# A change to a kernel

A Trainium2 kernel in Tile. Each change is traced through the code before it is run; then its result is given, and at the end why.

## The inputs

From the reference program:

~~~python
D_MODEL = 2048
BATCH = 1
SEQ = 256
DEPTH = 1
DEC_BATCH = 8
DEC_SEQ = 8
PAST_LEN = 1024
PAGE_SIZE = 128
D_CONV = D_MODEL // 2
CONV_WIDTH = 3
HEAD_DIM = 64
N_HEADS = (D_MODEL // 2) // HEAD_DIM
N_KV_HEADS = N_HEADS // 4
GROUP = N_HEADS // N_KV_HEADS
D_ATTN = N_HEADS * HEAD_DIM
D_KV = N_KV_HEADS * HEAD_DIM
WINDOW = 128
NUM_BUCKETS = 32
MAX_DISTANCE = 128
D_FF = -(-8 * D_MODEL // (3 * 256)) * 256
EPS = 1e-6
SPLIT_SIZES = (D_CONV, D_CONV, D_CONV, D_ATTN, D_KV, D_KV, D_MODEL, D_MODEL)
D_IN_PROJ = 3 * D_CONV + D_ATTN + 2 * D_KV + 2 * D_MODEL
kernel_name = 'hybrid_shortconv_swa_sink_decoder_step'
_drawn_inputs = setup_inputs
def setup_inputs(seed: int = 0) -> dict:
    key = jax.random.key(seed)
    ks = jax.random.split(key, 20)
    f32 = jnp.float32
    wc = min(WINDOW, PAST_LEN)
    def nrm(k, shape, scale):
        return jax.random.normal(k, shape, f32) * scale
    return {
        'x_prompt': nrm(ks[0], (BATCH, SEQ, D_MODEL), 1.0),
        'x_sample': nrm(ks[1], (DEC_BATCH, DEC_SEQ, D_MODEL), 1.0),
        'cache_k': nrm(ks[2], (DEPTH, DEC_BATCH, wc, N_KV_HEADS, HEAD_DIM), 1.0),
        'cache_v': nrm(ks[3], (DEPTH, DEC_BATCH, wc, N_KV_HEADS, HEAD_DIM), 1.0),
        'state_conv': nrm(ks[4], (DEPTH, DEC_BATCH, CONV_WIDTH - 1, D_CONV), 1.0),
        'rel_bias': nrm(ks[5], (NUM_BUCKETS, N_HEADS), 0.5),
        'w_in': nrm(ks[6], (DEPTH, D_MODEL, D_IN_PROJ), D_MODEL ** -0.5),
        'w_conv': nrm(ks[7], (DEPTH, CONV_WIDTH, D_CONV), CONV_WIDTH ** -0.5),
        'w_conv_out': nrm(ks[8], (DEPTH, D_CONV, D_MODEL), D_CONV ** -0.5),
        'sinks': nrm(ks[9], (DEPTH, N_HEADS), 0.5),
        'w_attn_out': nrm(ks[10], (DEPTH, D_ATTN, D_MODEL), D_ATTN ** -0.5),
        'w_o': nrm(ks[11], (DEPTH, D_MODEL, D_MODEL), D_MODEL ** -0.5),
        'g_mix': 1.0 + nrm(ks[12], (DEPTH, D_MODEL), 0.02),
        'g_ffn': 1.0 + nrm(ks[13], (DEPTH, D_MODEL), 0.02),
        'w_gate': nrm(ks[14], (DEPTH, D_MODEL, D_FF), D_MODEL ** -0.5),
        'w_up': nrm(ks[15], (DEPTH, D_MODEL, D_FF), D_MODEL ** -0.5),
        'w_down': nrm(ks[16], (DEPTH, D_FF, D_MODEL), D_FF ** -0.5),
        'g_final': 1.0 + nrm(ks[17], (D_MODEL,), 0.02),
    }
def setup_inputs(seed=0):
    import zlib
    import numpy as np
    out = dict(_drawn_inputs(seed))
    spreads = {}
    factors = {'sinks': 8.0, 'g_ffn': 4.149, 'g_final': 2.825}
    for name, (base, spread) in spreads.items():
        noise = np.random.default_rng([zlib.crc32(name.encode()), seed]).standard_normal(out[name].shape)
        drawn = base * np.exp(spread * noise) if base else spread * noise
        out[name] = __import__('jax').numpy.asarray(drawn.astype(out[name].dtype))
    for name, factor in factors.items():
        out[name] = (out[name] * factor).astype(out[name].dtype)
    return out
~~~

## The kernel

This version passes the check below. Parts that the changes do not touch are left out, as marked.

~~~python
import math
from contextlib import ExitStack
import concourse.bass as bass
import concourse.tile as tile
from concourse import mybir
from concourse._compat import with_exitstack
F32 = mybir.dt.float32
F32R = mybir.dt.float32r
AF = mybir.ActivationFunctionType
ALU = mybir.AluOpType
AX = mybir.AxisListType
PSUM = bass.MemoryType.PSUM
D = 2048
TP, NB, TS = 256, 8, 8
T = TP + NB * TS
DC = 1024
NH, NKV, HD, GRP = 16, 4, 64, 4
DKV = NKV * HD
WIN = 128
NBK = 32
FF = 5632
EPS = 1e-6
NEG = -1.0e30
P = 128
KC = D // P
CW = 256
KT = 4
O_B, O_C, O_H, O_Q = 0, DC, 2 * DC, 3 * DC
O_GC = O_Q + NH * HD
O_GA = O_GC + D
EL = 384
VX = 16 + KC * T
LAG = 3
VW = 16
E0 = D - 512
TR = T - P
NS = 5
JS = T // NS
NP = 8
JT = T // NP
JR = P // NP
JM = 2 * JT - JR
XB = [1] * 4 + [2] * 6
LEAD_X, LEAD_C, LEAD_A, LEAD_M, LEAD_F, LEAD_L = 16, 8, 8, 24, 56, 36
LEAD_W = 4
TOK = [(0, 128), (128, 128), (256, 64)]
@with_exitstack
def hybrid_layer(ctx: ExitStack, tc: tile.TileContext, a: dict, o: list):
    nc = tc.nc
    y_0, y_r, nk_p, nv_p, nk_s, nv_s, ncv = o
    w_in, w_kv, w_co, w_ao, w_o, w_g, w_u, w_d = (
        a[n] for n in ("w_in", "w_kv", "w_conv_out", "w_attn_out", "w_o", "w_gate", "w_up", "w_down")
    )
    cst = ctx.enter_context(tc.tile_pool(name="cst", bufs=1))
    wp = ctx.enter_context(tc.tile_pool(name="wp", bufs=3))
    wk = ctx.enter_context(tc.tile_pool(name="wk", bufs=2))
    acc = ctx.enter_context(tc.tile_pool(name="acc", bufs=4, space=PSUM))
    aux_p = ExitStack()
    aux = [aux_p.enter_context(tc.tile_pool(name="aux", bufs=4, space=PSUM))]
    dr = ctx.enter_context(tc.tile_pool(name="dr", bufs=1, space=bass.MemoryType.DRAM))
    def ps_acc(name):
        return acc.tile([P, 512], F32, tag="acc", name=name)
    def ps_aux(name):
        return aux[0].tile([P, 512], F32, tag="aux", name=name)
    uid = [0]
    def u(s):
        uid[0] += 1
        return f"{s}_{uid[0]}"
    def after(*marks):
        es = ExitStack()
        for m in marks:
            es.enter_context(tc.issue_after(m.ins))
        return es
    UL = TP + 2 + NB * (TS + 2)
    def tmp(tag, name):
        return wk.tile([P, UL], F32, tag=tag, name=u(name))
    def raw_tile():
        return wp.tile([P, KT, CW], F32, tag="wraw", name=u("wraw"), bufs=4)
    def placed(ap):
        return ap.rearrange("p (s j) -> p s j", s=NP)
    def turns(ap):
        return ap.rearrange("p s (i b) -> p i s b", b=4)
    def fives(ap):
        return ap.rearrange("p (s j) -> p s j", s=NS)
    def rows_in(flat, lead, step, at):
        def row(k):
            return fives(flat[:, lead:lead + NS * step])[:, :, at(k):at(k) + JS]
        return row
    def row_tiles(pool, names, n, lead, tags=None):
        step = n * JS + 16
        size = -(-(lead + NS * step) // JS) * JS
        tiles = [pool.tile([P, size], F32R, tag=t, name=n_) for n_, t in zip(names, tags or names)]
        return [rows_in(t, lead, step, lambda k: k * JS) for t in tiles]
    def part_tiles():
        hi = wp.tile([P, KT, CW], F32R, tag="whi", name=u("whi"), bufs=3)
        lo = wp.tile([P, KT, CW], F32R, tag="wlo", name=u("wlo"), bufs=3)
        return hi, lo
    def split_to(hi, lo, src):
        last["hi"] = nc.scalar.activation(hi, src, AF.Copy)
        last["lo"] = nc.vector.tensor_sub(lo, src, hi.bitcast(F32))
    def load_cols(w, k0, n, c0, behind=()):
        raw = raw_tile()
        mark["load"] = nc.sync.dma_start(raw[:, :n, :], w[c0 // CW, :, k0:k0 + n, :])
        hi, lo = part_tiles()
        with after(*behind):
            split_to(hi[:, :n, :], lo[:, :n, :], raw[:, :n, :])
        return hi, lo
    mark = {}
    side_work = [None]
    pending = []
    last = {}
    def tick():
        if side_work[0] is not None:
            with after(*last.values()):
                next(side_work[0], None)
    def passes(order, end):
        seq, low = [], []
        for k, c in order:
            if end and low and low[-1][1] != c:
                seq, low = seq + low, []
            seq += [(k, c, 0), (k, c, 1)]
            low.append((k, c, 2))
            if len(low) > LAG:
                seq.append(low.pop(0))
        return seq + low
    def in_turn(order, wide):
        groups = [[kc for kc in order if kc[1] // wide == g] for g in range(4 // wide)]
        return [(k, c, m) for g in groups for m in range(3) for k, c in g]
    def down_parts():
        tiles = (wp.tile([P, KT * CW + 64], F32R, tag=t, name=u(t), bufs=3) for t in ("whi", "wlo"))
        return [t[:, LEAD_W:LEAD_W + KT * CW].rearrange("p (k n) -> p k n", k=2) for t in tiles]
    def product(load, nk, xh, xl, name, tiles=None, loaded=None):
        ps = [ps_acc(u(name)) for _ in range(2)]
        k0 = 0
        for n in tiles or [min(KT, nk - k) for k in range(0, nk, KT)]:
            hi, lo = load(k0, n)
            if loaded:
                loaded()
            order = [(k, c) for k in range(n) for c in range(2)]
            if k0 + n == nk:
                order.sort(key=lambda kc: kc[1])
            for k, c, i in passes(order, k0 + n == nk):
                kc = k0 + k
                w, x = ((hi, xh), (hi, xl), (lo, xh))[i]
                last["mm"] = nc.tensor.matmul(
                    turns(fives(ps[c][:, :T])), w[:, k, c * P:(c + 1) * P], turns(x(kc)),
                    start=(kc == 0 and i == 0), stop=(kc == nk - 1 and i == 2),
                )
            k0 += n
            while pending:
                with after(last["lo"], last["mm"]):
                    pending.pop(0)()
            tick()
        return ps
    def two_parts(src, tags=("ta", "tb")):
        n = src.shape[-1]
        hi, lo = (wk.tile([P, UL], F32R, tag=t, name=u("part"))[:, :n] for t in tags)
        nc.scalar.activation(hi, src, AF.Copy)
        nc.vector.tensor_sub(lo, src, hi.bitcast(F32))
        return hi, lo
    def nudge(rows, weights, n=T):
        x, w = (bass.AP(r.tensor, r.offset, [list(r.ap[0]), [1, m]]) for r, m in ((rows(0), n), (weights(0), P)))
        nc.tensor.matmul(ps_aux(u("nudge"))[:, :n], w, x, start=True, stop=True)
    def over_partitions(out, parts):
        for i, x in enumerate(parts):
            nc.tensor.matmul(out, ones_r, x, start=i == 0, stop=i == 1)
    def flip(ap):
        *rest, (step, n) = ap.ap
        return bass.AP(ap.tensor, ap.offset + (n - 1) * step, [*rest, (-step, n)])
    ident = cst.tile([P, P], F32, name="ident")
    ones = cst.tile([P, 1], F32, name="ones")
    ones_r = cst.tile([P, P], F32R, name="ones_r")
    nc.vector.memset(ones, 1.0)
    nc.vector.tensor_copy(ones_r, ones.to_broadcast([P, P]))
    st_sb = cst.tile([P, 8, 2 * NB], F32, name="st_sb")
    sink_bc = cst.tile([P, NH], F32, name="sink_bc")
    nsink = cst.tile([P, NH], F32, name="nsink")
    sink_s = cst.tile([P, 1], F32, name="sink_s")
    bias_s = cst.tile([P, WIN + TS], F32, name="bias_s")
    blk = cst.tile([64, NB], F32, name="blk")
    rb = cst.tile([P, T], F32, name="rb")
    rbsq = cst.tile([P, T], F32, name="rbsq")
    def rstd_of(ss, shape, name, pool, out=None):
        v = pool.tile(shape, F32, tag=f"rs_v{shape[1]}", name=u(name))
        nc.vector.tensor_scalar(v, ss, 1.0 / D, EPS, op0=ALU.mult, op1=ALU.add)
        return inv_root(v, shape, name, pool, out)
    def inv_root(v, shape, name, pool, out=None):
        s = pool.tile(shape, F32, tag=f"rs_s{shape[1]}", name=u(name))
        r = pool.tile(shape, F32, tag=f"rs_r{shape[1]}", name=u(name))
        last["root"] = nc.scalar.activation(s, v, AF.Sqrt)
        nc.vector.reciprocal(r, s)
        nc.vector.scalar_tensor_tensor(s, r, -0.5, r, op0=ALU.mult, op1=ALU.mult)
        nc.vector.tensor_mul(s, s, v)
        out = r if out is None else out
        last["inv"] = nc.vector.scalar_tensor_tensor(out, s, 1.5, r, op0=ALU.add, op1=ALU.mult)
        return out
    def sum_root(ss, shape, name, pool):
        v, s, r = (pool.tile(shape, F32, name=name + x) for x in "vsr")
        nc.scalar.activation(s, ss, AF.Sqrt, bias=eps, scale=1.0 / D)
        nc.scalar.activation(v, ss, AF.Identity, bias=eps, scale=1.0 / D)
        nc.vector.reciprocal(r, s)
        nc.vector.scalar_tensor_tensor(s, r, -0.5, r, op0=ALU.mult, op1=ALU.mult)
        nc.vector.tensor_mul(s, s, v)
        nc.vector.scalar_tensor_tensor(r, s, 1.5, r, op0=ALU.add, op1=ALU.mult)
        return r
    xp = ctx.enter_context(tc.tile_pool(name="xp", bufs=1))
    xh, xl = row_tiles(xp, ("xh_t", "xl_t"), KC, LEAD_X, ("xh", "xl"))
    xv = xp.tile([P, VX + 56], F32, name="xv")
    g_mix, g_ffn, wcv, g_fin = xv[:, 0:VW], xv[:, VX:VX + 16], xv[:, VX + 16:VX + 40], xv[:, VX + 40:]
    hT = xv[:, VW:VX].rearrange("p (k t) -> p k t", k=KC)
    e_scr = dr.tile([NH, EL], F32, name="e_scr")
    def in_pair(c0, name, **kw):
        return product(lambda k0, n: load_cols(w_in, k0, n, c0), KC, xh, xl, name, **kw)
    zp = ExitStack()
    zz = zp.enter_context(tc.tile_pool(name="zz", bufs=1, side="right"))
    qs = zz.tile([P, 2, NB, GRP * TS], F32, name="qs")
    kT = zz.tile([P, 2, T], F32, name="kT")
    vT = zz.tile([P, 2, T], F32, name="vT")
    vn = [zz.tile([P, DKV], F32, name=f"vn{t}") for t in range(3)]
    xacc = zz.tile([P, T], F32, name="xacc")
    rel = zz.tile([NBK, NH], F32, name="rel")
    oh = zz.tile([NBK, WIN], F32, name="oh")
    rel_r = zz.tile([NBK, 2, NH], F32R, name="rel_r")
    oh_r = zz.tile([NBK, WIN], F32R, name="oh_r")
    sp = ExitStack()
    st = sp.enter_context(tc.tile_pool(name="st", bufs=1))
    def x_load(i, eng=nc.sync):
        c0, c1 = (VW + sum(XB[:j]) * T if 0 < j < len(XB) else j and VX + 56 for j in (i, i + 1))
        return eng.dma_start(xv[:, c0:c1], a["x_v"][:, c0:c1])
    x_load(0)
    first_w = wp.tile([P, KT // 2, 2 * DKV], F32, tag="wraw", name="first_w", bufs=4)
    nc.scalar.dma_start(first_w[:, 0, 0:CW], w_kv[0, :, 0, 0:CW])
    nc.sync.dma_start(first_w[:, 0, CW:], w_kv[0, :, 0, CW:])
    behind = x_load(1, nc.scalar)
    first_root = st.tile([P, 1], F32, name="first_root")
    nc.gpsimd.memset(ident, 0.0)
    nc.gpsimd.affine_select(
        out=ident, in_=ident, compare_op=ALU.not_equal, fill=1.0, base=0, pattern=[[-1, P]],
        channel_multiplier=1,
    )
    wm = ps_aux("wm")
    one = lambda n: nc.const_aps.tensor(1.0, [P, n], mybir.dt.bfloat16)
    for n in [CW] * 15 + [P] * 7:
        nc.tensor.matmul(wm[:, :n], one(P), one(n), start=True, stop=True)
    def x_prep(kc):
        if kc == 0:
            m1 = nc.vector.tensor_scalar(xh(kc), fives(hT[:, kc, :]), g_mix[:, kc:kc + 1], None, op0=ALU.mult)
        else:
            m1 = nc.scalar.activation(xh(kc), fives(hT[:, kc, :]), AF.Copy, scale=g_mix[:, kc:kc + 1])
        m2 = nc.vector.scalar_tensor_tensor(
            xl(kc), fives(hT[:, kc, :]), g_mix[:, kc:kc + 1], xh(kc).bitcast(F32),
            op0=ALU.mult, op1=ALU.subtract,
        )
        mark[kc] = (m1, m2)
    CK = 2 * DKV
    pairs = {0: first_w}
    def load_kv(k0, n):
        if k0 - k0 % 2 not in pairs:
            pairs[k0] = wp.tile([P, KT // 2, CK], F32, tag="wraw", name=u("wraw"), bufs=4)
        raw = pairs[k0 - k0 % 2][:, k0 % 2:]
        if k0 == 0:
            with after(behind):
                nc.scalar.activation(first_root, ones, AF.Sqrt)
        else:
            nc.sync.dma_start(raw[:, :n, :], w_kv[0, :, k0:k0 + n, :])
        hi = wp.tile([P, KT // 2, CK], F32R, tag="whi", name=u("whi"), bufs=3)
        lo = wp.tile([P, KT // 2, CK], F32R, tag="wlo", name=u("wlo"), bufs=3)
        with after(*mark[k0]):
# ... lines 269 to 271 left out
                last["lo"] = nc.vector.tensor_sub(lo[:, 0, :], raw[:, 0, :], hi[:, 0, :].bitcast(F32))
            elif k0 == 4:
                for k in range(n):
                    split_to(hi[:, k, :], lo[:, k, :], raw[:, k, :])
            else:
                split_to(hi[:, :n, :], lo[:, :n, :], raw[:, :n, :])
        return hi, lo
    def kv_product(tiles, x_after):
        ps = [ps_acc(u("kv")) for _ in range(4)]
        k0 = 0
        x_prep(0)
        for i, n in enumerate(tiles):
            if k0 == 6:
                nudge(xh, xl)
            hi, lo = load_kv(k0, n)
            if i == 0:
# ... lines 288 to 296 left out
            for k, c, m in seq:
                kc = k0 + k
                if k0 and (k, c, m) == (0, 3 if n > 1 else 1, 0) and k0 + n < KC:
                    for kk in range(tiles[i + 1]):
                        x_prep(k0 + n + kk)
                    tick()
                w, x = ((hi, xh), (hi, xl), (lo, xh))[m]
                last["mm"] = nc.tensor.matmul(
                    turns(fives(ps[c][:, :T])), w[:, k, c * P:(c + 1) * P], turns(x(kc)),
                    start=(kc == 0 and m == 0), stop=(kc == KC - 1 and m == 2),
                )
            k0 += n
# ... lines 309 to 312 left out
    gate = st.tile([P, 1], F32, name="gate")
    def small_loads():
        behind = nc.gpsimd.tensor_copy(gate, xh(7)[:, 0, 0:1].bitcast(F32))
        with after(behind):
            nc.gpsimd.dma_start(rel, a["rel_bias"])
            nc.gpsimd.dma_start(oh, a["c_onehot"])
            nc.gpsimd.dma_start(sink_bc, sk[0].partition_broadcast(P))
            nc.gpsimd.dma_start(sink_s, bass.AP(sk.tensor, sk.offset, [[1, NH], [0, TS], [1, 1]]))
            nc.gpsimd.dma_start(st_sb, a["state_t"])
            nc.gpsimd.dma_start(blk, a["c_block"])
    def squares(*chunks):
        for k in chunks:
            t = tmp("t" + "abcd"[k % 4], "sq")[:, :T] if k else xacc
            nc.scalar.activation(t, hT[:, k, :], AF.Square)
            if k:
                nc.vector.tensor_add(xacc, xacc, t)
# ... lines 329 to 353 left out
        def tile(shape, dtype, tag, name):
            return tmp({"v": "tb", "s": "tc", "r": "td"}[tag[3]], name)[:, :shape[1]]
    def first_norm():
        squares(12, 13, 14, 15)
        nc.vector.tensor_scalar(nsink, sink_bc, -1.0, None, op0=ALU.mult)
        e_sb = pr.tile([P, 2, 2 * WIN], F32, tag="w", name="e_sb", bufs=1).rearrange("p g k -> p (g k)")[:NH, :EL]
        nc.vector.memset(e_sb, NEG)
# ... lines 361 to 376 left out
        nc.gpsimd.dma_start(
            bias_s, bass.AP(e_scr.tensor, e_scr.offset + WIN - TS, [[EL, NH], [1, TS], [1, WIN + TS]])
        )
        for _ in range(3):
            yield
    yp = ExitStack()
    yy = yp.enter_context(tc.tile_pool(name="yy", bufs=1))
    cv_h, cv_l = row_tiles(yy, ("cv_h", "cv_l"), 8, LEAD_C)
    at_row = 2 * NS * JS + JS
    at_t = yy.tile([P, LEAD_A + 8 * at_row + 16], F32R, name="at_t")
    def at_rows(part):
        return [rows_in(at_t, LEAD_A + ch * at_row, 2 * JS + 16, lambda _: part * JS)(0) for ch in range(8)]
    at_h, at_l = (rows.__getitem__ for rows in (at_rows(0), at_rows(1)))
    g18 = yy.tile([P, 8, 2 + 2 * NB], F32, name="g18")
    pr_p = ExitStack()
    pr = pr_p.enter_context(tc.tile_pool(name="pr", bufs=1, side="right"))
    k2 = pr.tile([P, NKV, 2, TP], F32R, name="k2")
    k2h, k2l = k2[:, :, 0], k2[:, :, 1]
    sides = pr.tile([P, 2, WIN], F32, name="sides")
    nc.gpsimd.memset(sides, 1.0)
    nc.gpsimd.affine_select(
        out=sides[:, 0], in_=sides[:, 0], compare_op=ALU.is_ge, fill=0.0, base=-1, pattern=[[-1, WIN]],
        channel_multiplier=1,
    )
    nc.gpsimd.tensor_tensor(sides[:, 1], sides[:, 1], sides[:, 0], op=ALU.subtract)
    def q2(ch, par):
        o = LEAD_A + ch * at_row + par * TP
        return at_t[:, o:o + TP]
    def kv_natural(t):
# ... lines 406 to 413 left out
        if t > 0:
            kn = pr.tile([P, 4, WIN], F32, tag="s", name=u("kn"), bufs=3).rearrange("p g k -> p (g k)")[:, :DKV]
            nc.vector.tensor_copy(kn[:tn, :], pk[:tn, 256:512])
            if t == 1:
                nc.gpsimd.dma_start(nk_p[0, 0].rearrange("t h d -> t (h d)"), kn)
                nc.gpsimd.dma_start(nv_p[0, 0].rearrange("t h d -> t (h d)"), vn[1])
            else:
                for dst, s in ((nk_s, kn), (nv_s, vn[2])):
                    nc.gpsimd.dma_start(
                        dst[0, :, WIN - TS:WIN].rearrange("b t h d -> b t (h d)"), s[:tn, :]
                    )
    def cache_shift():
        for b in range(0, NB, 2):
            for dst, src in ((nk_s, a["cache_k"]), (nv_s, a["cache_v"])):
                with after(mark["load"]):
                    nc.sync.dma_start(
                        dst[0, b:b + 2, 0:WIN - TS].rearrange("b t h d -> t b (h d)"),
                        src[0, b:b + 2, TS:WIN].rearrange("b t h d -> t b (h d)"),
                    )
                yield
    def bias_load(kv, gp):
        bias = pr.tile([P, 2, 2 * WIN], F32, tag="bias", name=u("bias"), bufs=2)
        nc.gpsimd.dma_start(
            bias,
            bass.AP(
                e_scr.tensor, e_scr.offset + (kv * GRP + gp * 2) * EL, [[1, P], [EL, 2], [1, 2 * WIN]]
            ),
        )
        return bias
    def prompt_scores(kv, gp, bias):
        j, par = kv // 2, kv % 2
        s = pr.tile([P, 4, WIN], F32, tag="s", name=u("s"), bufs=3)
        ps1, ps0 = ps_aux(u("ps1")), ps_aux(u("ps0"))
        for gi in range(2):
# ... lines 448 to 452 left out
            nc.tensor.matmul(
                ps0[:, gi * 256:(gi + 1) * 256].rearrange("p (two k) -> p two k", two=2), q[:, 0:WIN],
                k2[:, kv, :, 0:WIN], start=True, stop=True,
            )
        w = pr.tile([P, 2, 2 * WIN], F32, tag="w", name=u("w"), bufs=1)
# ... lines 458 to 463 left out
    def prompt_softmax(kv, gp, s):
        h0 = kv * GRP + gp * 2
        mx = wk.tile([P, 2, 2], F32, tag="mx", name=u("mx"))
        den = wk.tile([P, 2, 2], F32, tag="den", name=u("den"))
        es = wk.tile([P, 2, 2], F32, tag="es", name=u("es"))
        nc.vector.tensor_reduce(mx.rearrange("p b g -> p (b g)"), s, axis=AX.X, op=ALU.max)
        nc.vector.scalar_tensor_tensor(
            mx, mx, -1.0, nsink[:, h0:h0 + 2].unsqueeze(1).to_broadcast([P, 2, 2]),
            op0=ALU.mult, op1=ALU.min,
        )
        nc.vector.tensor_add(es, sink_bc[:, h0:h0 + 2].unsqueeze(1).to_broadcast([P, 2, 2]), mx)
# ... lines 475 to 481 left out
    def prompt_norm(s, den, es):
        nc.vector.tensor_add(den, den, es)
        nc.vector.reciprocal(den, den)
        for n in range(4):
            nc.vector.tensor_scalar(s[:, n], s[:, n], den[:, n // 2, n % 2:n % 2 + 1], None, op0=ALU.mult)
    def prompt_pt(s):
        pt = pr.tile([P, 3, 2 * WIN], F32, tag="pT", name=u("pT"), bufs=4)
# ... lines 489 to 499 left out
    def prompt_pv(j, gp, pts):
        po = ps_aux(u("po"))
        steps = ((0, 0, 0, True, True), (1, 0, 1, True, False), (1, 1, 2, False, True))
        for b, t, kb, st_, sp_ in steps:
            for par in range(2):
# ... lines 505 to 513 left out
    def two_to(dh, dl, src):
        nc.scalar.activation(dh, src, AF.Copy)
        nc.vector.tensor_sub(dl, src, dh.bitcast(F32))
    def prompt_attention():
# ... lines 518 to 520 left out
        for i in range(len(units) + 3):
            if i < len(units):
# ... lines 523 to 526 left out
                sm[i] = prompt_softmax(*units[i], sc[i])
            if i >= 3 and (i - 3) % 4 == 3:
                for n in (i - 5, i - 3):
                    kv, gp = units[n]
# ... lines 531 to 539 left out
    def sample_attention(sm):
        kf = sm.tile([P, NB, 2, W2], F32, name="kf")
        for h in range(0, NB, 2):
            nc.gpsimd.dma_start(kf[:, h:h + 2, :, 0:WIN], a["cache_kt"][:, h:h + 2])
        s = sm.tile([P, NB, W2], F32, name="s_s")
# ... lines 545 to 549 left out
        yield
        for base in range(0, NB, 3):
            ps = ps_aux(u("pss"))
            n = min(3, NB - base)
            for b in range(base, base + n):
                o0 = (b - base) * W2
                for kv in range(NKV):
                    j, par = kv // 2, kv % 2
                    rows = slice(par * 64, par * 64 + 64)
                    nc.tensor.matmul(
                        ps[kv * 32:(kv + 1) * 32, o0:o0 + W2], qs[rows, j, b, :], kf[rows, b, j, :],
                        start=True, stop=True,
                    )
            nc.vector.tensor_add(
                s[:, base:base + n, :], ps[:, 0:n * W2].rearrange("p (b k) -> p b k", b=n),
                flip(bias_s).unsqueeze(1).to_broadcast([P, n, W2]),
            )
        yield
        yield
        def vals(b):
            cv = sm.tile([P, DKV], F32, tag="ckv", name=u("cv"), bufs=8)
            nc.gpsimd.dma_start(cv, a["cache_v"][0, b].rearrange("t h d -> t (h d)"))
            return cv
        cvs = {b: vals(b) for b in range(NB)}
        mx = wk.tile([P, NB], F32, tag="smx", name="smx")
        den = wk.tile([P, NB], F32, tag="sden", name="sden")
        es = wk.tile([P, NB], F32, tag="ses", name="ses")
        nc.vector.tensor_reduce(mx, s, axis=AX.X, op=ALU.max)
        nc.vector.tensor_scalar(mx, mx, sink_s, -1.0, op0=ALU.max, op1=ALU.mult)
        nc.vector.tensor_scalar(es, mx, sink_s, None, op0=ALU.add)
        yield
        for b in range(NB):
# ... lines 582 to 588 left out
        for b in range(NB):
            nc.vector.tensor_scalar(s[:, b, :], s[:, b, :], den[:, b:b + 1], None, op0=ALU.mult)
        pn = sm.tile([P, NB, TS], F32, name="pnew")
        nc.vector.tensor_copy(pn, s[:, :, WIN:W2])
        yield
        ptw = sm.tile([P, NB * P], F32, name="ptw")
# ... lines 595 to 601 left out
        pns = sm.tile([64, P], F32, name="pns")
        nc.vector.tensor_copy(pns, pp[:64, 0:P])
        ptn = sm.tile([64, NB, P], F32, name="ptn")
# ... lines 605 to 611 left out
        for j in range(2):
            for par in range(2):
                kv = j * 2 + par
                nc.tensor.matmul(
                    pos[j][par * 64:(par + 1) * 64, 0:256].rearrange("p (b r) -> p b r", b=NB),
                    vn[2][:64, kv * HD:(kv + 1) * HD], ptn[:, :, kv * 32:(kv + 1) * 32],
                    start=True, stop=False,
                )
        for b in range(NB):
# ... lines 621 to 636 left out
    def keys_twice():
        for kv in range(NKV):
            j, r0 = kv // 2, kv % 2 * 64
            src = kT[r0:r0 + 64, j, 0:TP]
            for o0 in (r0, 64 - r0):
                nc.scalar.activation(k2h[o0:o0 + 64, kv, :], src, AF.Copy)
            for o0 in (r0, 64 - r0):
                nc.vector.tensor_sub(k2l[o0:o0 + 64, kv, :], src, k2h[r0:r0 + 64, kv, :].bitcast(F32))
            yield
    def kv_work():
        yield from first_norm()
        for t in range(3):
            kv_natural(t)
            yield
        yield from keys_twice()
    def attention():
        yield from prompt_attention()
        pr_p.close()
        with tc.tile_pool(name="sm", bufs=1, side="right") as sm:
            yield from sample_attention(sm)
# ... lines 657 to 671 left out
    for j in range(2):
        for gp in range(2):
            if (j, gp) == (1, 0):
                nudge(xh, xl)
            ps = in_pair(O_Q + (j * 2 + gp) * CW, "q")
            pending.append(lambda j=j, gp=gp, ps=ps: q_out(j, gp, ps))
# ... lines 678 to 724 left out
    assert left == 0, left
    side_work[0] = None
    zp.close()
    mp_ = ExitStack()
    mm = mp_.enter_context(tc.tile_pool(name="mm", bufs=1, side="right"))
    m_h, m_l = row_tiles(mm, ("m_h", "m_l"), KC, LEAD_M)
    def conv_state():
        nc.gpsimd.dma_start(ncv, g18)
        yield
        yield from cache_shift()
    side_work[0] = conv_state()
    for mp in range(8):
        c0 = mp * CW
        sg = {}
        for nm, off, tag in (("gc", O_GC, "ta"), ("ga", O_GA, "tb")):
            ps = in_pair(off + c0, nm)
            for c in range(2):
# ... lines 742 to 744 left out
                sg[nm, c] = t
        ps = product(
            lambda k0, n: load_cols(w_co, k0, n, c0), 8,
            cv_h, cv_l, "yc",
        )
        for c in range(2):
            nc.vector.tensor_mul(sg["gc", c], ps[c][:, :T], sg["gc", c])
        ps = product(
            lambda k0, n: load_cols(w_ao, k0, n, c0), 8, at_h, at_l, "ya",
        )
# ... lines 755 to 760 left out
    hp = ctx.enter_context(tc.tile_pool(name="hp", bufs=1))
    hacc = hp.tile([P, T], F32, name="hacc")
    rb2 = hp.tile([P, T], F32, name="rb2")
    hh, hl = row_tiles(xp, ("hh_t", "hl_t"), KC, LEAD_X, ("xh", "xl"))
    for mp in range(8):
        c0 = mp * CW
        ps = product(
            lambda k0, n: load_cols(w_o, k0, n, c0), KC,
            m_h, m_l, "wo",
        )
        for c in range(2):
            k = mp * 2 + c
            nc.vector.tensor_add(hT[:, k, :], ps[c][:, :T], hT[:, k, :])
            nc.scalar.activation(hh(k), fives(hT[:, k, :]), AF.Copy, scale=g_ffn[:, k:k + 1])
            nc.vector.scalar_tensor_tensor(
                hl(k), fives(hT[:, k, :]), g_ffn[:, k:k + 1], hh(k).bitcast(F32),
                op0=ALU.mult, op1=ALU.subtract,
            )
            if k == 0:
                nc.gpsimd.tensor_tensor(hacc, hT[:, k, :], hT[:, k, :], op=ALU.mult)
            else:
                t = tmp("tc", "sq")[:, :T]
                nc.gpsimd.tensor_tensor(t, hT[:, k, :], hT[:, k, :], op=ALU.mult)
                nc.gpsimd.tensor_tensor(hacc, hacc, t, op=ALU.add)
    mp_.close()
    aux_p.close()
    aux[0] = ctx.enter_context(tc.tile_pool(name="aux2", bufs=3, space=PSUM))
    row_p = ctx.enter_context(tc.tile_pool(name="row_p", bufs=1, space=PSUM))
    rowacc = row_p.tile([P, 512], F32, name="rowacc")
    fp = ctx.enter_context(tc.tile_pool(name="fp", bufs=1))
    op = ctx.enter_context(tc.tile_pool(name="op", bufs=1))
    FH = (28, 16)
    A_ALL = NP * (FH[0] * JM + 32) + LEAD_L + FH[0] * P
    ylow = op.tile([P, E0], F32, name="ylow")
    def a_rows(half):
        nf = FH[half]
        per = nf // 2
        step = per * JM + 16
        flat = fp.tile([P, LEAD_F + A_ALL], F32R, tag="at", name=u("a_t"))[:, LEAD_F:]
        ends = [2 * NP * step + LEAD_L + i * nf * P for i in range(3)]
        def move(k):
            g = k // per * NP * step
            return placed(flat[:, g:g + NP * step])[:, :, k % per * JM:(k % per + 1) * JM]
        low, first = (lambda k, e=e: flat[:, e + k * P:e + (k + 1) * P] for e in ends[:2])
        return move, low, first, flat[:, ends[2]:] if half else None
    def parts_of(row):
        return placed(row[:, 0:P]), placed(row[:, P:])
    def h_parts(k):
        return parts_of(hT[:, k, :])
    def down(half, c0):
        nf, f0 = FH[half], half * FH[0]
        ps = [ps_acc(u("dn")) for _ in range(4)]
        low = ps_aux(u("dl")) if c0 < E0 else rowacc
        sets = [[k] for k in range(0, nf, 2)]
        sets[-2:] = [sets[-2] + sets[-1]]
        for i, k0s in enumerate(sets):
            parts = {}
            for k0 in k0s:
                raw = wp.tile([P, 2, 512], F32, tag="wraw", name=u("wraw"), bufs=4)
                nc.sync.dma_start(raw, w_d[c0 // 512, :, f0 + k0:f0 + k0 + 2, :])
                hi, lo = down_parts()
                split_to(hi, lo, raw)
                for j in range(2):
                    parts[k0 + j] = (hi[:, j, :], lo[:, j, :])
            end = i == len(sets) - 1
            order = [(k, c) for k in parts for c in range(4)]
            if end or i == 0:
                order.sort(key=lambda kc: kc[1])
            for k, c, m in in_turn(order, 2 if end else 4):
                cs = slice(c * P, (c + 1) * P)
                if m == 0:
                    nc.tensor.matmul(
                        turns(placed(ps[c])), parts[k][0][:, cs], turns(a_move(k)), start=k == 0, stop=False
                    )
                elif m == 1 and c == (2 if k > k0s[0] + 1 else 0):
                    nc.tensor.matmul(
                        low, a_low(k), parts[k][0], start=k == 0, stop=k == nf - 1 and c0 < E0
                    )
                elif m == 2:
                    last["mm"] = nc.tensor.matmul(
                        turns(placed(ps[c])[:, :, 0:JT]), parts[k][1][:, cs], turns(a_move(k)[:, :, 0:JT]),
                        start=False, stop=k == nf - 1,
                    )
            if len(pending) > 1 and i == 3:
                with after(last["lo"], last["mm"]):
                    pending.pop()()
        mark["out"] = []
        for c in range(4):
            k = c0 // P + c
            got, (first, rest) = placed(ps[c]), h_parts(k)
            nc.vector.tensor_add(first, first, got[:, :, 0:JR])
            nc.vector.tensor_add(rest, rest, got[:, :, JR:JT])
            mark["out"].append(nc.vector.tensor_add(rest, rest, got[:, :, JT:]))
        if c0 < E0:
            ys = ylow[:, c0:c0 + 512]
            if half == 0:
                nc.scalar.activation(ys, low, AF.Copy)
            else:
                nc.vector.tensor_add(ys, low, ys)
        if pending:
            with after(mark["out"][-1]):
                pending.pop()()
    for half in range(2):
        f0 = 0 if half == 0 else FH[0]
        nf = FH[half]
        a_move, a_low, a_first, free = a_rows(half)
        for fpair in range(nf // 2):
            c0 = (f0 + fpair * 2) * P
            psg = product(
                lambda k0, n: load_cols(w_g, k0, n, c0), KC,
                hh, hl, "fg",
            )
            if half == 0 and fpair == 0:
                pss = ps_aux("pss2")
                over_partitions(pss[:, :T], two_parts(hacc, ("tc", "td")))
                rstd_of(pss[:, :T], [P, T], "r2", hp, out=rb2)
            gs = []
            for c in range(2):
                t, t2 = tmp("ta", "gs")[:, :T], tmp("tb", "sg")[:, :T]
                nc.vector.tensor_mul(t, psg[c][:, :T], rb2)
                last["sig"] = nc.scalar.activation(t2, t, AF.Sigmoid)
                nc.vector.tensor_mul(t, t, t2)
                nc.vector.tensor_mul(t, t, rb2)
                gs.append(t)
            if fpair == 0:
                nudge(hh, hl)
            psu = product(
                lambda k0, n: load_cols(w_u, k0, n, c0), KC,
                hh, hl, "fu",
            )
            for c in range(2):
                nc.vector.tensor_mul(gs[c], psu[c][:, :T], gs[c])
                f = fpair * 2 + c
                (first, rest), row = parts_of(gs[c]), a_move(f)
                nc.scalar.activation(row[:, :, JR:JT], rest, AF.Copy)
                last["hi"] = nc.scalar.activation(row[:, :, 0:JR], first, AF.Copy)
                nc.vector.tensor_sub(row[:, :, JT:], rest, row[:, :, JR:JT].bitcast(F32))
                last["lo"] = nc.vector.tensor_sub(placed(a_low(f)), first, row[:, :, 0:JR].bitcast(F32))
                if half == 1:
                    nc.scalar.activation(a_first(f), gs[c][:, 0:P], AF.Copy)
        if half == 1:
            ya = xp.tile([P, 2, D], F32, tag="xh", name="ya")
            y0, gfb = ya[:, 0, :], ya[:, 1, :]
            nc.gpsimd.dma_start(gfb, a["g_final"].partition_broadcast(P))
            ssf = op.tile([P, 4], F32, name="ssf")
            yacc = op.tile([P, TR], F32, name="yacc")
            def row_squares(i, src):
                jk = op.tile([P, 512], F32, tag="jk", name=u("jk"))
                nc.scalar.activation(
                    jk[:, :src.shape[-1]], src, AF.Square, scale=D ** -0.5, accum_out=ssf[:, i:i + 1]
                )
            def rows_of(c0):
                pt = ps_aux(u("fa"))
                for c in range(4):
                    nc.tensor.transpose(pt[:, c * P:(c + 1) * P], hT[:, c0 // P + c, 0:P], ident)
                y = y0[:, c0:c0 + 512]
                nc.vector.tensor_add(y, pt, ylow[:, c0:c0 + 512])
                row_squares(c0 // 512, y)
                nc.vector.tensor_mul(y, y, gfb[:, c0:c0 + 512])
            def rest_square(k):
                sq = tmp("td", "sq")[:, :TR] if k else yacc
                nc.scalar.activation(sq, hT[:, k, P:T], AF.Square)
                return sq
            def rest_factor(k):
                rest = hT[:, k, P:T]
                last["hi"] = nc.scalar.activation(rest, rest, AF.Copy, scale=g_fin[:, k:k + 1])
            def rest_of(chunks):
                for k in chunks:
                    sq = rest_square(k)
                    if k:
                        nc.vector.tensor_add(yacc, yacc, sq)
                    rest_factor(k)
            warm = op.tile([P, 1], F32, name="warm")
            eps = op.tile([P, 1], F32, name="eps")
            nc.vector.memset(eps, EPS)
            with after(last["sig"]):
                nc.scalar.activation(warm, ones, AF.Sqrt)
        for c0 in range(0, D if half == 0 else E0, 512):
            down(half, c0)
            if half == 1:
                pending.append(lambda c0=c0: rows_of(c0))
                pending.append(lambda c0=c0: rest_of(range(c0 // P, c0 // P + 4)))
    nf = FH[1]
    es = slice(E0, D)
    held = []
    more = xp.tile([P, 5 * KT * CW + 64], F32R, tag="xl", name="more")
    blocks = [
        t[:, o + i * KT * CW:o + (i + 1) * KT * CW].rearrange("p (k n) -> p k n", k=2)
        for t, o in ((free, 0), (more, 36)) for i in range(5)
    ]
    for j in range(nf // 2):
        raw = wp.tile([P, 2, 512], F32, tag="wraw", name=u("wraw"), bufs=4)
        nc.sync.dma_start(raw, w_d[E0 // 512, :, FH[0] + 2 * j:FH[0] + 2 * j + 2, :])
        if j < 5:
            hi, lo = blocks[2 * j:2 * j + 2]
        else:
            hi, lo = down_parts()
        with after(*(mark["out"][j:j + 1] if j == 2 else mark["out"][3:] if j > 2 else ())):
            split_to(hi, lo, raw)
        held += [(hi[:, i, :], lo[:, i, :]) for i in range(2)]
    ps = [ps_acc(u("dn")) for _ in range(4)]
    sets = [(k, k + 1) for k in range(0, nf, 2)]
    sets[-2:] = [sets[-2] + sets[-1]]
    for i, ks in enumerate(sets):
        end = i == len(sets) - 1
        order = [(k, c) for k in ks for c in range(4)]
        if end or i == 0:
            order.sort(key=lambda kc: kc[1])
        for k, c, m in in_turn(order, 1 if end else 4):
            cs = slice(c * P, (c + 1) * P)
            if m == 0:
                nc.tensor.matmul(
                    turns(placed(ps[c])[:, :, JR:]), held[k][0][:, cs], turns(a_move(k)[:, :, JR:]),
                    start=k == 0, stop=k == nf - 1,
                )
            elif m == 2:
                last["mm"] = nc.tensor.matmul(
                    turns(placed(ps[c])[:, :, 0:JT]), held[k][1][:, cs], turns(a_move(k)[:, :, 0:JT]),
                    start=False, stop=k == nf - 1, skip_group_check=True,
                )
        if pending and i % 2 == 1:
            with after(last["lo"], last["mm"]):
                pending.pop(0)()
    s3, h3, v, s, r = (op.tile([P, 1], F32, name=n) for n in ("s3", "h3", "vf", "sf", "rr"))
    nc.vector.tensor_reduce(s3, ssf[:, 0:3], axis=AX.X, op=ALU.add)
    nc.vector.tensor_scalar(s3, s3, EPS, None, op0=ALU.add)
    nc.vector.tensor_scalar(h3, s3, -0.5, None, op0=ALU.mult)
    sqs = []
    for c in range(4):
# ... lines 990 to 1007 left out
    for k in range(nf):
        (wh, wl), xhk, xlk = held[k], a_first(k), a_low(k)
        for m, x in enumerate((xhk, xlk)):
            last["mm"] = nc.tensor.matmul(rowacc, x, wh, start=False, stop=k == nf - 1 and m == 1)
        if k == 3:
            with after(last["mm"]):
                pn = ps_aux("pn")
                nc.tensor.matmul(pn[:, :TR], ones_r.bitcast(F32), yacc, start=True, stop=True)
                for c in range(4):
                    last["mm"] = nc.tensor.matmul(
                        rowacc[:, c * P:(c + 1) * P], hT[:, E0 // P + c, 0:P], ident, start=False, stop=False,
                        is_transpose=True,
                    )
    rf = sum_root(pn[:, :TR], [P, TR], "rn", op)
    yqs = [raw_tile().rearrange("p k n -> p (k n)")[:, :5 * TR].rearrange("p (k t) -> p k t", t=TR) for _ in range(4)]
    ahead = ()
    for k0, k1 in ((0, 3), (3, 5), (5, 8), (8, 10), (10, 13), (13, 15), (15, KC)):
# ... lines 1025 to 1034 left out
    nc.vector.scalar_tensor_tensor(r, v, 1.5, r, op0=ALU.add, op1=ALU.mult)
    mul = lambda a0, a1: nc.vector.tensor_scalar(y0[:, a0:a1], y0[:, a0:a1], r, None, op0=ALU.mult)
    act = lambda a0, a1: nc.scalar.activation(y0[:, a0:a1], y0[:, a0:a1], AF.Copy, scale=r)
    send = lambda a0, a1: nc.sync.dma_start(y_0[:, a0:a1], y0[:, a0:a1])
# ... lines 1039 to 1047 left out
_INS = ['x_v', 'cache_k', 'cache_kt', 'cache_v', 'state_t', 'rel_bias', 'w_in', 'w_kv',
        'w_conv_out', 'sinks', 'w_attn_out', 'w_o', 'w_gate', 'w_up', 'w_down', 'g_final']
_OUTS = [(P, D), (P, KC, T - P), (1, 1, WIN, NKV, HD), (1, 1, WIN, NKV, HD),
         (1, NB, WIN, NKV, HD), (1, NB, WIN, NKV, HD), (P, 8, 2 + 2 * NB)]
def _bucket(dist):
    half = NBK // 2
    if dist < half:
        return dist
    return min(half + int(math.log(dist / half) / math.log(WIN / half) * (NBK - half)), NBK - 1)
def kernel(**inputs):
    import numpy as _np
# ... lines 1059 to 1068 left out
    def by_feature(rows):
        return _np.asarray(rows).T.reshape(-1, P, rows.shape[0]).transpose(1, 0, 2)
# ... lines 1071 to 1075 left out
    def by_block(w, n=CW):
        return w.reshape(-1, P, w.shape[1] // n, n).transpose(2, 1, 0, 3)
# ... lines 1078 to 1088 left out
    for name, v in [(n, inputs[n]) for n in _INS] + [("c_onehot", onehot), ("c_block", block)]:
        v = _np.ascontiguousarray(v)
        arrays[f"in_{name}_dram"] = v
        args[name] = nc.dram_tensor(f"in_{name}_dram", v.shape, _mybir.dt.from_np(v.dtype), kind="ExternalInput").ap()
    for i, shape in enumerate(_OUTS):
        outs.append(nc.dram_tensor(f"out_{i}_dram", shape, F32, kind="ExternalOutput").ap())
# ... lines 1095 to 1099 left out
    rest = _np.asarray(res[1]).transpose(2, 1, 0).reshape(T - P, D)
    res[:2] = _np.concatenate([res[0], rest[:TP - P]])[None], rest[TP - P:].reshape(NB, TS, D)
    res.insert(4, ncv[:2].reshape(1, 1, 2, DC))
    return (*res, ncv[2:].reshape(1, NB, 2, DC))
~~~

## The check

Each version is built for the chip and then run in the instruction-level simulator with its race detector on. The run must end, and the outputs must be finite and agree with the reference within bounds. A version can fail by a data race, a semaphore race, a deadlock, NaN or inf, wrong values, a read of memory that it has not written, or a refusal by the build. The simulator fills memory that was never written with NaN and refuses most reads of bytes that still belong to an earlier tile. Tile gives a tile its slot at its first write; tiles of one tag take their slots in the order in which the code first writes them, while other ready work may be reordered; a deadlock over slots is found when the kernel is built.

## Change 1, to the kernel above

~~~diff
--- before.py
+++ after.py
@@ -129,7 +129,23 @@
     def down_parts():
         tiles = (wp.tile([P, KT * CW + 64], F32R, tag=t, name=u(t), bufs=3) for t in ("whi", "wlo"))
         return [t[:, LEAD_W:LEAD_W + KT * CW].rearrange("p (k n) -> p k n", k=2) for t in tiles]
-    def product(load, nk, xh, xl, name, tiles=None, loaded=None):
+    def probe(kind, hi, lo, xh, xl, k0):
+        down, places, dist, lead = kind
+        way = "d" if down else "u"
+        out = aux[0].tile([P, 512], F32, tag="aux", name=f"r{way}{'xabcdefgh'[places]}{'abcdefghijklmnopqrstuvwxyz'[dist % 64 // 4]}{'abcdefgh'[lead // 4]}")
+        run = T // places
+        for n in range(24):
+            k, c, i = n // 6, n // 3 % 2, n % 3
+            w, x = ((hi, xh), (hi, xl), (lo, xh))[i]
+            x0 = x(0)
+            base = x0.offset - LEAD_X + 32 + lead + k * run // 32 * 32
+            if down:
+                xa = bass.AP(x0.tensor, base + run - 4, [list(x0.ap[0]), [-4, run // 4], [dist, places], [1, 4]])
+            else:
+                xa = bass.AP(x0.tensor, base, [list(x0.ap[0]), [4, run // 4], [dist, places], [1, 4]])
+            to = out[:, :T].rearrange("p (i s b) -> p i s b", s=places, b=4)
+            nc.tensor.matmul(to, w[:, k, c * P:(c + 1) * P], xa, start=True, stop=True)
+    def product(load, nk, xh, xl, name, tiles=None, loaded=None, kind=None):
         ps = [ps_acc(u(name)) for _ in range(2)]
         k0 = 0
         for n in tiles or [min(KT, nk - k) for k in range(0, nk, KT)]:
@@ -146,6 +162,8 @@
                     turns(fives(ps[c][:, :T])), w[:, k, c * P:(c + 1) * P], turns(x(kc)),
                     start=(kc == 0 and i == 0), stop=(kc == nk - 1 and i == 2),
                 )
+            if kind and k0 == 8:
+                probe(kind, hi, lo, xh, xl, k0)
             k0 += n
             while pending:
                 with after(last["lo"], last["mm"]):
@@ -860,6 +878,10 @@
         if pending:
             with after(mark["out"][-1]):
                 pending.pop()()
+    names = [(0, 1, 320, 0)] + [(1, 1, 320, p) for p in (0, 16)] + [(1, 2, 1040, p) for p in range(0, 32, 4)]
+    names += [(0, 2, 1040, 0), (0, 2, 1040, 16)] + [(1, 2, 1024 + d, 0) for d in (0, 4, 8, 24, 32)] + [(1, 2, 1032, 12)]
+    names += [(1, 4, 1040, 0), (1, 4, 1032, 0), (0, 4, 1040, 0)]
+    kinds = {(0, 2 + i // 2, i % 2): n for i, n in enumerate(names)}
     for half in range(2):
         f0 = 0 if half == 0 else FH[0]
         nf = FH[half]
@@ -868,7 +890,7 @@
             c0 = (f0 + fpair * 2) * P
             psg = product(
                 lambda k0, n: load_cols(w_g, k0, n, c0), KC,
-                hh, hl, "fg",
+                hh, hl, "fg", kind=kinds.get((half, fpair, 0)),
             )
             if half == 0 and fpair == 0:
                 pss = ps_aux("pss2")
@@ -886,7 +908,7 @@
                 nudge(hh, hl)
             psu = product(
                 lambda k0, n: load_cols(w_u, k0, n, c0), KC,
-                hh, hl, "fu",
+                hh, hl, "fu", kind=kinds.get((half, fpair, 1)),
             )
             for c in range(2):
                 nc.vector.tensor_mul(gs[c], psu[c][:, :T], gs[c])
~~~

### Trace

1. Hunks, in order.
 - Hunk 1 adds `probe`. It takes one PSUM tile of tag `aux` with a fixed name and issues 24 matmuls from `hi`, `lo` and hand-built patterns over the tensors of `xh` and `xl`. `product` gains `kind=None`.
 - Hunk 2 calls `probe` after the matmuls of the trip with `k0 == 8`.
 - Hunk 3 builds `names` and the dictionary `kinds`, keyed by (half, fpair, 0 or 1).
 - Hunks 4 and 5 pass `kind` to the `fg` and `fu` products. Their moving operands are `hh` and `hl`.

2. Which calls get a kind? `names` holds 1 + 2 + 8 + 2 + 5 + 1 + 3 = 22 entries. The keys run from (0, 2, 0) to (0, 2 + 21 // 2, 1) = (0, 12, 1). Half 0 has `FH[0] // 2` = 14 values of `fpair`, so every kind is used once. The first is (0, 1, 320, 0) on the gate product of fpair 2. A tuple of four is truthy, so `if kind and k0 == 8` fires. With KC = 16 and KT = 4, k0 takes 0, 4, 8, 12, so there is one probe per such product.

3. Names: could an index run off a string? `'xabcdefgh'[places]` takes 1, 2 or 4. `dist % 64 // 4` is 0 for 320 and 1024, 4 for 1040, and at most 8 for 1056. `lead // 4` is at most 7. All are in range. The (way, places, distance, lead) combinations are distinct, so the names are distinct as well.

4. The PSUM side. After `aux_p.close()` the pools hold `acc` 4 banks, `aux2` 3 and `row_p` 1, which is 8 banks. The probe uses the existing tag, so it adds no bank. The tile is [P, 512] F32, exactly 2 KiB. Each matmul writes 320 columns with `start=True`; the Trainium skill's PSUM page says such a matmul clears the bank's bits and overwrites, so the 24 writes do not need each other's sums. The tile has no reader, and its slot is released after its last matmul. The bank belongs to this tile only, so no open `acc` group loses its bits. This place holds.

5. The stationary side. At k0 = 8, `n` is 4, and `load_cols` fills `hi[:, :4, :]` and `lo[:, :4, :]`. In the probe, `k, c, i = n // 6, n // 3 % 2, n % 3` gives k 0 to 3, c 0 or 1, and columns up to 255. Both parts are written by `split_to` first. The probe lies before the next `load_cols`, and the tags `whi` and `wlo` have three slots, so the slots are only held a little longer, on TensorE's own queue.

6. Shapes. For places = 1, run = 320 and `xa` is [80, 1, 4] per partition; `to` is [i = 80, s = 1, b = 4]. For places = 2, run = 160 and both are [40, 2, 4]. For places = 4, run = 80 and both are [20, 4, 4]. Dim 0 is copied from `x0.ap[0]`, so it steps one row. The downward form starts at `base + run - 4` and steps -4, thus covering base to base + run - 1.

7. Who writes the moving bytes? `row_tiles(xp, ("hh_t", "hl_t"), KC, LEAD_X, ...)` has JS = 320 / 5 = 64, step = 16 * 64 + 16 = 1040, and a size of 5248 elements. Row k is written in five pieces: 16 + 1040 s + 64 k, 64 long. All 16 rows of `hh` and `hl` are written in the `w_o` loop. So the written columns are:
 - block 0: 16 to 1039
 - block 1: 1056 to 2079
 - block 2: 2096 to 3119
 - block 3: 3136 to 4159
 - block 4: 4176 to 5199

 The 16 columns between blocks, for example 1040 to 1055, are written by neither `nc.scalar.activation(hh(k), ...)` nor the `hl(k)` subtraction. Does the earlier `xh_t` in the same slot fill them? It has the same lead and step and its `x_prep` writes the same pieces, so not there either; and those bytes would be another tile's in any case.

8. Do the probes stay inside the written blocks? `x(0).offset` is 16 columns into the tile, so `base` = 32 + lead + `k * run // 32 * 32`.
 - Two places: k * 160 gives 0, 160, 320, 480. With lead 28 and k = 3, base is 540 and the piece ends at 699, inside block 0. With dist 1040 the second piece is 1580 to 1739, inside block 1. The least start of a second piece is dist 1024, k = 0: 1056, which is exactly the first column of block 1. These 16 kinds close.
 - Four places, dist 1040: starts 32, 1072, 2112, 3152 plus 0, 64, 160 or 224, each inside its block.
 - Four places, dist 1032: at k = 0 the starts are 32, 1064, 2096, 3128. Block 3 begins at 3136, so 3128 to 3135 lie in the gap 3120 to 3135.

9. One place, the first kind met. k * 320 gives 0, 320, 640, 960, all multiples of 32. Bases are 32, 352, 672, 992. The first three end at 351, 671 and 991, inside block 0. The last, k = 3 (n = 18 to 23), covers 992 to 1311. That runs over 1040 to 1055, the gap. The two downward kinds with lead 0 and 16 cover 992 to 1311 and 1008 to 1327, and meet the same gap.

10. Could existing code already have made such a read harmless? `nudge(hh, hl)` reads 320 columns from offset 16, i.e. 16 to 335, and 128 weights from 16, all written. The ordinary products use `turns(x(kc))`, which take only the five written pieces. So the crossing is new, in both `hh` (i = 0 and 2) and `hl` (i = 1). The matmul streams all the elements its pattern names, so the gap bytes really are fetched.

11. Does it matter that the PSUM result is unread? The outputs would not change, since no reader takes the probe tile. The check, however, faults a read of memory that was not written, and this read happens at the operand.

12. Weighing. The certain fault on any schedule is the first probe, half 0, fpair 2, gate product, n = 18: columns 1040 to 1055 of `hh_t` have no writer. Dependencies and banks held in steps 4 and 5, so no race or build failure comes before it. The forecast is a refused read of unwritten bytes; the 1032 four-place probe would repeat it later.

Verdict before the run: it reads memory that it has not written, or goes out of bounds (chance of passing: 9 in 100).

### Result

The version read memory that it had not written, or went out of bounds.

~~~text
RuntimeError: Attempt to read data for sbuf tensor hh_t_6434 (id: 719) accessed memory that's partially uninitialized
~~~

## Trying a fix

Steps 7, 9 and 12 found it: `hh_t_6434` in the message is the `hh` row tile, whose gap 1040 to 1055 the one-place reads cross at k = 3. Step 8's 1032 kind starts at 3128, before 3136. One `base` line sets both.

~~~diff
--- before.py
+++ after.py
@@ -139,5 +139,5 @@
             w, x = ((hi, xh), (hi, xl), (lo, xh))[i]
             x0 = x(0)
-            base = x0.offset - LEAD_X + 32 + lead + k * run // 32 * 32
+            base = x0.offset - LEAD_X + 64 + lead + k * run // 32 * 32 % 960
             if down:
                 xa = bass.AP(x0.tensor, base + run - 4, [list(x0.ap[0]), [-4, run // 4], [dist, places], [1, 4]])
~~~

One-place bases are now 64, 384, 704 and 64 plus lead, so lead 16 ends at 1039, the last written column of block 0. The 1032 four-place kind starts block 3 at 3160. Two-place second pieces start at 1088 or later and stay in block 1. Alignment modulo 32, distances, directions and all 24 matmuls per kind remain, and no memory is added. The remaining risk is a second fault in the unusual patterns, hidden by the early stop. Chance of passing: 90 in 100.

The patched version passed the check.

The pass confirms that all the moved patterns read written columns and that nothing else in the probes fails the check; the patched version was not run on a chip. For the check the patch cures the fault, with all 22 kinds and no added order. It gives up the fourth distinct start of the one-place kinds, since k = 3 now repeats the columns of k = 0. Neither the shift to 64 nor `% 960` was tested alone.

## Why change 1 failed

The deciding rule is the check's: a plain matmul's read of memory that was never written fails, even where the result of the matmul has no reader. Before the change nothing read the gaps between the blocks: the products take only `turns(x(kc))`, which names the written pieces, and `nudge(hh, hl)` reads columns 16 to 335. The probe's PSUM tile has no reader, and the later `aux2` uses printed begin with `start=True` or a transpose, so by the code a chip's outputs would not change (not run).

On a chip. Only the checker objects to this; by the code and the pages no harm to the result on a chip follows (not run).

The trace in hindsight. Step 9 decided it, with step 7 showing that the gap columns have no writer; steps 7 to 9 hold when recounted, the size of 5248 and the 16 two-place kinds included. The result settles that the check objects although the PSUM result is unread, as step 11 expected. The second place, named in step 8, got no run of its own; in the patched version that pattern starts block 3 at 3160, inside the written columns. No step rested on left-out lines.

To carry over. When a change adds hand-built access patterns over a tile that is laid out in blocks with gaps, list the written column ranges and compute each pattern's first and last column for every trip, since a run longer than what remains of a block, or a piece that starts short of its block, reads padding that nothing wrote.
